# Opening loads of an RMSNorm kernel: the first eight row groups of tile 0 and the gamma row re-cut into different DMA pieces

A Trainium2 kernel in Tile, reviewed for correctness before it was run.

## The reference

~~~python
import numpy as np
def setup_inputs():
    batch, seq, dim = 16, 1024, 512
    return {
        "x": np.random.randn(batch, seq, dim).astype(np.float32),
        "gamma": np.ones(dim, dtype=np.float32),
    }
def reference(x: np.ndarray, gamma: np.ndarray) -> np.ndarray:
    eps = 1e-5
    rms = np.sqrt(np.mean(x ** 2, axis=-1, keepdims=True) + eps)
    return (x / rms * gamma).astype(np.float32)
import numpy as _np_drawn
_drawn = setup_inputs
def setup_inputs():
    _np_drawn.random.seed(118808517)
    return _drawn()
~~~

## The kernel before

This version passed the check below.

~~~python
from contextlib import ExitStack
import concourse.bass as bass
import concourse.tile as tile
from concourse import bass_utils, mybir
from concourse._compat import with_exitstack
@with_exitstack
def kernel_body(
    ctx: ExitStack,
    tc: tile.TileContext,
    x: bass.AP,
    gamma: bass.AP,
    out: bass.AP,
):
    nc = tc.nc
    P = nc.NUM_PARTITIONS
    eps = 1e-5
    fp32 = mybir.dt.float32
    AF = mybir.ActivationFunctionType
    OP = mybir.AluOpType
    xf = x.flatten_outer_dims()
    of = out.flatten_outer_dims()
    N, D = xf.shape
    R = 32
    assert N == 4 * P * R
    xv = xf.rearrange("(t p r) d -> t p r d", p=P, r=R)
    ov = of.rearrange("(t p r) d -> t p r d", p=P, r=R)
    ctx.enter_context(tc.manual_schedule())
    nc.scalar.addr_align(128, offset=0, max_nops=0)
    const = ctx.enter_context(tc.tile_pool(name="const", bufs=1))
    stats = ctx.enter_context(tc.tile_pool(name="stats", bufs=9))
    psum = ctx.enter_context(tc.tile_pool(name="psum", bufs=1, space=bass.MemoryType.PSUM))
    slots = [const.tile([P, R, D], fp32, name=f"slot{i}") for i in range(3)]
    before_scale = []
    def load(t, slot, r0, r1):
        dma = nc.sync.dma_start(out=slots[slot][:, r0:r1], in_=xv[t][:, r0:r1])
        before_scale.append((slot, r0, r1, dma))
    def store(t, slot, r0, r1):
        dma = nc.sync.dma_start(out=ov[t][:, r0:r1], in_=slots[slot][:, r0:r1])
        before_scale.append((slot, r0, r1, dma))
    gamma_row = const.tile([1, D], fp32)
    pieces = (0, 128, 224, 320, 416, D)
    load(0, 0, 0, 1)
    load(0, 0, 1, 8)
    for c0, c1 in zip(pieces, pieces[1:]):
        nc.sync.dma_start(out=gamma_row[:, c0:c1], in_=gamma.unsqueeze(0)[:, c0:c1])
    load(0, 0, 8, 16)
    load(0, 0, 16, 32)
    load(1, 1, 0, 16)
    ones_col = const.tile([1, P], fp32)
    nc.gpsimd.memset(ones_col, 1.0)
    gamma_psum = psum.tile([P, 1, D], fp32, name="gamma_psum")
    nc.tensor.matmul(gamma_psum[:, 0], ones_col, gamma_row, start=True, stop=True)
    gamma_b = const.tile([P, 1, D], fp32)
    eps_t = const.tile([P, 1], fp32)
    nc.gpsimd.memset(eps_t, eps)
    table = const.tile([P, 1], fp32)
    nc.scalar.activation(out=table, in_=eps_t, func=AF.Sqrt)
    groups = [
        (0, 0, 7, (7,), 3),
        (0, 7, 9, (9,), 5),
        (0, 16, 16, (7, 9), 7),
        (1, 0, 16, (7, 9), 7),
        (1, 16, 16, (7, 5, 4), 7),
        (2, 0, 16, (7, 5, 4), 7),
        (2, 16, 16, (7, 5, 4), 7),
        (3, 0, 16, (7, 5, 4), 7),
        (3, 16, 16, (7, 5, 4), 3),
    ]
    slot_of = [0, 1, 2, 0]
    def square_sums(ss, t, g, r, m, k):
        if m == 9:
            sq = slots[2][:, 23:32, :]
        else:
            home, name, most = ((psum, "sq_psum", 7), (const, "sq_sbuf", 5))[k % 2]
            sq = home.tile([P, most, D], fp32, name=name)
        rows = slots[slot_of[t]][:, g + r : g + r + m, :]
        nc.scalar.activation(out=sq[:, :m], in_=rows, func=AF.Square)
        nc.vector.tensor_reduce(
            out=ss[:, r : r + m, 0], in_=sq[:, :m], axis=mybir.AxisListType.X, op=OP.add
        )
    def inverse_rms(ss, n):
        nc.scalar.activation(out=ss[:, :n, 0], in_=ss[:, :n, 0], func=AF.Sqrt, bias=eps_t, scale=1.0 / D)
        nc.vector.reciprocal(out=ss[:, :n, 0], in_=ss[:, :n, 0])
        return ss
    def scale_by_pool(rstd, t, g, n, share):
        part = slots[slot_of[t]][:, g + n - share : g + n, :]
        by_row = rstd[:, n - share : n].to_broadcast([P, share, D])
        nc.gpsimd.tensor_tensor(out=part, in0=part, in1=by_row, op=OP.mult)
        last = nc.gpsimd.tensor_tensor(
            out=part, in0=part, in1=gamma_b.to_broadcast([P, share, D]), op=OP.mult
        )
        before_scale.append((slot_of[t], g + n - share, g + n, last))
    def scale(rstd, t, g, r0, r1):
        x = slots[slot_of[t]]
        for r in range(r0, r1):
            nc.scalar.activation(out=x[:, g + r, :], in_=x[:, g + r, :], func=AF.Copy, scale=rstd[:, r])
    def times_gamma(t, g, r0, r1):
        part = slots[slot_of[t]][:, g + r0 : g + r1, :]
        scaled = nc.vector.tensor_tensor(
            out=part, in0=part, in1=gamma_psum.to_broadcast([P, r1 - r0, D]), op=OP.mult
        )
        for slot, b0, b1, earlier in before_scale:
            if slot == slot_of[t] and b0 < g + r1 and g + r0 < b1:
                tc.declare_no_dep(scaled.ins, earlier.ins, reason="ScalarE waited for it before it scaled these rows")
    def transfers(t, g):
        if (t, g) == (0, 0):
            load(1, 1, 16, 32)
            store(0, 0, 0, 1)
            load(2, 2, 0, 23)
        elif (t, g) == (0, 7):
            store(0, 0, 1, 16)
        elif (t, g) == (0, 16):
            store(0, 0, 16, 32)
            load(2, 2, 23, 32)
            load(3, 0, 0, 16)
        elif (t, g) == (1, 0):
            store(1, 1, 0, 1)
            load(3, 0, 16, 32)
        elif (t, g) == (1, 16):
            store(1, 1, 1, 32)
        elif (t, g) == (2, 16):
            store(2, 2, 0, 32)
        elif (t, g) == (3, 0):
            store(3, 0, 0, 16)
        elif (t, g) == (3, 16):
            store(3, 0, 16, 32)
    def pieces_of(group):
        t, g, n, pieces, share = group
        ss = stats.tile([P, 16, 1], fp32, name="ss")
        r = 0
        todo = []
        for k, m in enumerate(pieces):
            todo.append((ss, t, g, r, m, k))
            r += m
        return ss, todo
    ss, todo = pieces_of(groups[0])
    for piece in todo:
        square_sums(*piece)
    rstd = inverse_rms(ss, groups[0][2])
    nc.scalar.copy(out=gamma_b[:, 0], in_=gamma_psum[:, 0])
    for k, group in enumerate(groups):
        t, g, n, pieces, share = group
        mine = n - share
        half = (mine + 1) // 2
        ahead = groups[k + 1 :][:1]
        ss, todo = pieces_of(ahead[0]) if ahead else (None, [])
        scale_by_pool(rstd, t, g, n, share)
        for piece in todo[:2]:
            square_sums(*piece)
        scale(rstd, t, g, 0, half)
        for piece in todo[2:]:
            square_sums(*piece)
        scale(rstd, t, g, half, mine)
        times_gamma(t, g, 0, mine)
        transfers(t, g)
        for nxt in ahead:
            rstd = inverse_rms(ss, nxt[2])
_INS = ['x', 'gamma']
_OUTS = [((16, 1024, 512), 'float32')]
def kernel(**inputs):
    import numpy as _np
    import concourse.bacc as _bacc
    import concourse.tile as _tile
    from concourse import mybir as _mybir
    from concourse.bass_utils import run_bass_kernel_spmd as _run
    nc = _bacc.Bacc("TRN2", target_bir_lowering=False, num_devices=1)
    arrays, args = {}, []
    for name in _INS:
        a = _np.ascontiguousarray(inputs[name])
        if a.dtype.kind in "iu":
            a = a.astype(_np.int64)
        arrays[f"in_{name}_dram"] = a
        args.append(nc.dram_tensor(f"in_{name}_dram", a.shape, _mybir.dt.from_np(a.dtype), kind="ExternalInput").ap())
    for i, (shape, dtype) in enumerate(_OUTS):
        dt = _mybir.dt.from_np(_np.dtype(dtype))
        args.append(nc.dram_tensor(f"out_{i}_dram", shape, dt, kind="ExternalOutput").ap())
    with _tile.TileContext(nc) as tc:
        kernel_body(tc, *args)
    r = _run(nc, [arrays], core_ids=[0])
    got = tuple(r.results[0][f"out_{i}_dram"] for i in range(len(_OUTS)))
    return got[0]
~~~

## The change

The change re-cuts the first transfers so that ScalarE can start on the first rows of tile 0 sooner. A flat view of slot 0 lets the first half row go to 126 partitions, the rest of rows 0 to 8 to all partitions, and the last two partitions' half row in a small third transfer. Gamma is fetched in four equal 512-byte pieces instead of five uneven ones, so the opening still issues ten DMAs. The new loads join `before_scale`, so VectorE's gamma multiply can still skip its redundant waits on them.

~~~diff
--- before.py
+++ after.py
@@ -33,15 +33,21 @@
     before_scale = []
     def load(t, slot, r0, r1):
         dma = nc.sync.dma_start(out=slots[slot][:, r0:r1], in_=xv[t][:, r0:r1])
         before_scale.append((slot, r0, r1, dma))
+    def load_flat(c0, c1, p0, p1):
+        into = slots[0].rearrange("p r d -> p (r d)")[p0:p1, c0:c1]
+        dma = nc.sync.dma_start(out=into, in_=xv[0].rearrange("p r d -> p (r d)")[p0:p1, c0:c1])
+        before_scale.append((0, 0, 8, dma))
     def store(t, slot, r0, r1):
         dma = nc.sync.dma_start(out=ov[t][:, r0:r1], in_=slots[slot][:, r0:r1])
         before_scale.append((slot, r0, r1, dma))
     gamma_row = const.tile([1, D], fp32)
-    pieces = (0, 128, 224, 320, 416, D)
-    load(0, 0, 0, 1)
-    load(0, 0, 1, 8)
+    pieces = (0, 128, 256, 384, D)
+    wide = P - 2
+    load_flat(0, D // 2, 0, wide)
+    load_flat(D // 2, 8 * D, 0, P)
+    load_flat(0, D // 2, wide, P)
     for c0, c1 in zip(pieces, pieces[1:]):
         nc.sync.dma_start(out=gamma_row[:, c0:c1], in_=gamma.unsqueeze(0)[:, c0:c1])
     load(0, 0, 8, 16)
     load(0, 0, 16, 32)
~~~

## The check

The check is the build for the chip, then a run in the instruction-level simulator with its race detector on. The run must end, and the outputs must be finite and agree with the reference within bounds. The ways it can end:

A. it passes
B. a data race: two accesses to the same memory (SBUF, PSUM or DRAM) that nothing orders, a PSUM bank conflict among them
C. a semaphore race: a wait that different increments can meet, or an increment or clear that is not ordered with a wait and can change what the wait sees
D. deadlock or hang: instructions wait on each other for ever, whether the build finds the cycle, the simulator stops, or the run times out
E. NaN or inf turns up in an output or on the way
F. wrong values: finite, but they differ from the reference by more than the check allows
G. a read of memory that was never written or still holds another tile's data, or an access out of bounds
H. the build refuses the kernel: no space, an operand or instruction that the hardware rules do not allow, or a check of the builder such as low-precision accumulation
I. the chip stops the program with an error

## The review, before the run

**Coverage of slot 0.** Rows 0 to 8 are flat columns 0 to 4096.
- `load_flat(0, D // 2, 0, wide)` writes columns 0–255 of partitions 0–125.
- `load_flat(D // 2, 8 * D, 0, P)` writes columns 256–4095 of all 128 partitions.
- `load_flat(0, D // 2, wide, P)` writes columns 0–255 of partitions 126–127.

The three rectangles are disjoint and leave no gap. Rows 8–16 and 16–32 follow as before. No byte is unwritten, and no two loads write the same byte.

**Layout.** `xv[0]` is `p r d` with r and d contiguous, so `p (r d)` merges exactly. The slot tile is `[P, R, D]`, and its flat view stays inside one partition with dim 0 stepping one row. Source and destination use the same slice. Runs are 1024 and 15360 bytes. A DMA starting at partition 126 meets no rule against it.

**Gamma.** `(0, 128, 256, 384, D)` covers 512 columns. The K=1 matmul reads the whole row after all four pieces.

**Removed dependencies (least trust).** `declare_no_dep(scaled.ins, earlier.ins, ...)` is sound only if ScalarE really waited for each listed load.
- Group (0,0): the Square reads rows 0–6 on all partitions, which overlaps all three loads, so ScalarE waits for all three. The scale activations follow on the same engine, and `scaled` waits for their output on rows 0–3. The chain is load, Square, scale, multiply.
- Group (0,7): `scaled` covers rows 7–10. The `(0, 0, 8)` label also matches the two half-row loads, which touch only row 0. That names a pair with no real overlap, so nothing needed is dropped. The wide load does contain row 7, and the Square of rows 7–15 reads it after ScalarE has waited for it.
- Group (3,0): the old loads match again, long after stores and reloads of slot 0. The earlier version also named such stale pairs.

GpSimd's multiply on rows 4–6 reads bytes from the wide load. That dependency is not removed.

**Semaphores.** The 126-partition load would use 14 DMA engines and the 2-partition load 2. The Trainium skill, "DMA: Bandwidth & Descriptors", says the sequencer posts the remaining increments at once, so only the full 16 means the data landed. A semaphore shared by two DMAs in flight would then be risky.

The opening had 2+5+3 = 10 DMAs and now has 3+4+3 = 10. If eight hardware lanes rotate, DMA 8 reuses the lane of DMA 0, DMA 9 that of DMA 1 and DMA 10 that of DMA 2, exactly as before. Tile generates these waits, and the same reuse passed. The kernel writes no semaphore by hand. The new element is the smaller engine count of two of the `x` loads.

**Deadlock.** All loads sit on the SP queue in program order. The new ones have no predecessor to wait for. Lane reuse can only wait on earlier DMAs, so no cycle forms.

**PSUM and space.** `gamma_psum` takes one bank and `sq_psum` 7 × 2 KiB, eight banks in all, unchanged. No tile was added, so SBUF use is unchanged.

**Build.** The Square now depends on three DMAs instead of two; spreading the waits is Tile's work. `rearrange` is called directly on a tile, as `to_broadcast` already is. A strict `declare_no_dep` that refused an absent edge would be the one build risk. The stale pairs of tile 3 suggest that it tolerates one.

**Numerics.** Arithmetic and its order are untouched. `eps` and the `1/D` scale are as before.

Chances: A 89%, B 3%, C 3%, D 1%, E 0.5%, F 0.5%, G 1%, H 1.5%, I 0.5%.
Forecast: A

## The result

The version passed the check. It also gave the right result on a Trainium2 chip.

## Which parts matter

Each of these was run through the same check:

- the change without its part at lines 41 to 43 (from `pieces = (0, 128, 224, 320, 416, D)`) of the kernel before: passed the check

## Why

**What the runs show.** The changed kernel passed the check with the race detector on and gave the right result on a chip. The run with lines 41 to 43 kept as they were also passed. That variant leaves `load_flat` defined but never called, so it is the kernel before in all but name. It adds nothing about why the new loads are safe, so the account below rests on the code.

**Every byte is loaded once.** Rows 0 to 7 are flat columns 0 to 4095.
- `load_flat(0, D // 2, 0, wide)` covers columns 0–255 on partitions 0–125.
- `load_flat(0, D // 2, wide, P)` covers the same columns on partitions 126–127.
- `load_flat(D // 2, 8 * D, 0, P)` covers columns 256–4095 on all 128 partitions.

Had the third load been left out, two partitions would hold half a row never written, and the first Square would read those bytes (not run). Starting the second load at `D` would leave columns 256–511 unwritten in the same way (not run). Source and destination take the same slice of the same flattening, so no element moves to another place.

**The dropped dependencies.** This is the riskiest place. All three loads carry the label `(0, 0, 8, dma)`, and `declare_no_dep` waives any direct ordering of VectorE's multiply against each of them wherever the label matches. Three groups match.
- Group (0, 0) multiplies rows 0–3. Its Square reads rows 0–6 on all partitions, which touches all three loads. ScalarE therefore waits for each of them before it scales, and `scaled` still depends on those scale activations.
- Group (0, 7) multiplies rows 7–10. Only the wide load really holds row 7 (columns 3584–4095), and the Square of rows 7–15 reads that row first. The two half-row loads touch row 0 alone, so their label drops nothing that was needed.
- Group (3, 0) multiplies rows 0–8 of slot 0 after it was stored and refilled. The chain through the stores, `load(3, 0, 0, 16)`, Square and scale puts the old loads far behind. The kernel before matched its own old loads here too.

A slip that could break this is a labelled load whose rows VectorE multiplies without ScalarE having read or scaled them first. The removed edge could then have been the last one (not run).

**GpSimd.** `scale_by_pool` works on rows 4–6 in group (0, 0). Its dependency on the wide load is not touched by `declare_no_dep`.

**Gamma.** `pieces = (0, 128, 256, 384, D)` still spans 512 columns, and the matmul reads the whole `gamma_row`. A tuple ending short of `D` would feed unwritten bytes to the matmul (not run).

**DMA count.** The opening had 2 + 5 + 3 transfers and has 3 + 4 + 3. Later transfers therefore keep their places in the sequence of DMAs.

**Space.** Three slots take 192 KiB per partition, `sq_sbuf` 10, `gamma_b` and `gamma_row` 2 each and `ones_col` 0.5. With the small tiles this is about 207 KiB before padding. The Trainium skill's SBUF page gives about 208 KiB usable. The change loads straight into slot 0 and adds no tile. A 2 KiB staging row would not have fitted by this sum (not run).

**Not settled.** The runs do not show which semaphores the build gave to the loads, nor whether any needed edge rests on slack in the tracking. They also do not show whether the first Square starts sooner.

## On a chip

This version gave the right result on a Trainium2 chip, but that does not show that every arrival order of the DMAs is safe. By the Trainium skill's page "DMA: Bandwidth & Descriptors", a transfer over 126 partitions uses 14 engines by the stated rule and one over 2 partitions uses 2, and only the full count of 16 shows that all data landed. Nothing shown tells whether the simulator models that split.

## The review in hindsight

The forecast was right. Two steps decided it: the three rectangles were shown to tile rows 0 to 7 exactly, and each group that the shared label `(0, 0, 8)` matches was listed, with the chain "load, Square, scale, multiply" traced for group (0, 0) and ScalarE's wait named for group (0, 7).

Two places were thinner. For the stale match in tile 3 the review pointed to the kernel before and did not trace the chain. The semaphore paragraph hangs on "If eight hardware lanes rotate". The equal count of ten opening DMAs is solid, while the lane assignment is not shown.

The one build risk it named was a `declare_no_dep` that refuses a pair without a real edge. The pass closes that for this kernel: in group (0, 7) the two half-row loads share no bytes with the multiply, and the build accepted the declaration.

## What to carry to other kernels

When a load is re-cut into rectangles, write each one as partitions by flat columns and confirm that they cover the old region with no gap. When a dependency is waived by a label, list every later instruction the label matches, stale matches on a reused buffer included, and find for each real overlap another chain of waits, ending at that instruction, that still orders it. A label wider than the bytes is harmless only where that other chain exists or the bytes do not overlap.
